# A change to a kernel

A Trainium2 kernel in Tile. Each change is traced through the code before it is run; then its result is given, and at the end why.

## The inputs

From the reference program:

~~~python
D_MODEL = 1024
BATCH = 1
SEQ = 2048
DEPTH = 2
N_MIXERS = 2
N_ATTN_LAYERS = (DEPTH + 1) // 2
N_REC_LAYERS = DEPTH // 2
HEAD_DIM = 64
N_HEADS = D_MODEL // HEAD_DIM
N_KV_HEADS = 2
GROUP = N_HEADS // N_KV_HEADS
ATTN_WIDTH = N_HEADS * HEAD_DIM
KV_WIDTH = N_KV_HEADS * HEAD_DIM
ATTN_IN = 2 * ATTN_WIDTH + 2 * KV_WIDTH
WINDOW = 128
ATTN_BLOCK = 128
ROPE_THETA = 500000.0
ROPE_DIM = HEAD_DIM // 4
REC_HEADS = 8
REC_KEY_DIM = 128
REC_VALUE_DIM = D_MODEL // REC_HEADS
FORGET_DIM = REC_HEADS * REC_KEY_DIM
REC_WIDTH = REC_HEADS * REC_VALUE_DIM
REC_IN = 2 * FORGET_DIM + 2 * REC_WIDTH
REC_CHUNK = 32
NORM_EPS = 1e-6
DEPTH_2 = 1
D_MIX = D_MODEL
GLA_HEADS = 4
GLA_DK = 64
GLA_DV = 128
GLA_KW = GLA_HEADS * GLA_DK
GLA_VW = GLA_HEADS * GLA_DV
GLA_GATE_RANK = 16
GLA_TAU = 16.0
GLA_CHUNK = 64
RWKV_HEAD = 64
RWKV_W = D_MIX - GLA_VW
RWKV_HEADS = RWKV_W // RWKV_HEAD
RWKV_DECAY_RANK = 64
RWKV_A_RANK = 64
RWKV_GN_EPS = 64e-5
GLA_IN = sum(GLA_SPLITS)
def setup_inputs(seed=0):
    out = dict(first_inputs(seed))
    for name, value in second_inputs(seed + 1).items():
        if name != "x":
            out[name + "_2"] = value
    return out
def setup_inputs(seed=0):
    import zlib
    import numpy as np
    out = dict(_drawn_inputs(seed))
    spreads = {}
    factors = {'attn_sinks': 5.612,
     'rec_gnorm_w': 3.957,
     'gla_gate_bias_2': 4.971,
     'gla_norm_w_2': 4.459,
     'rwkv_w_up_2': 4.257,
     'rwkv_a0_2': 6.77,
     'rwkv_k_k_2': 4.081,
     'rwkv_k_a_2': 3.382,
     'rwkv_ln_w_2': 4.76,
     'rwkv_ln_b_2': 22.312}
    for name, (base, spread) in spreads.items():
        noise = np.random.default_rng([zlib.crc32(name.encode()), seed]).standard_normal(out[name].shape)
        drawn = base * np.exp(spread * noise) if base else spread * noise
        out[name] = __import__('jax').numpy.asarray(drawn.astype(out[name].dtype))
    for name, factor in factors.items():
        out[name] = (out[name] * factor).astype(out[name].dtype)
    return out
~~~

## The kernel

This version passes the check below. Parts that the changes do not touch are left out, as marked.

~~~python
import math
from contextlib import ExitStack
import numpy as np
import concourse.bass as bass
import concourse.tile as tile
from concourse import mybir
from concourse._compat import with_exitstack
F32 = mybir.dt.float32
F32R = mybir.dt.float32r
BF16 = mybir.dt.bfloat16
I32 = mybir.dt.int32
AF = mybir.ActivationFunctionType
ALU = mybir.AluOpType
AX = mybir.AxisListType
PSUM = bass.MemoryType.PSUM
DRAM = bass.MemoryType.DRAM
P = 128
D = 1024
TQ = 512
MXB = 1
NK = D // P
EPS = 1e-6
GN_EPS = 64e-5
MASKED = -1e30
MAGIC = 12582912.0
EXPM05 = math.exp(-0.5)
def _two_pi_parts(n=5, bits=7):
    parts, rest = [], 2.0 * math.pi
    for _ in range(n - 1):
        step = 2.0 ** (math.floor(math.log2(rest)) - bits + 1)
        part = math.floor(rest / step) * step
        parts.append(part)
        rest -= part
    parts.append(rest)
    return parts
TWO_PI = _two_pi_parts()
def shape_constants():
# ... lines 38 to 52 left out
    lv[:, 0] = np.where(s == t, 0.5, 0.0)
    for n, m in enumerate((1, 2, 4, 8, 16)):
        pair = (s // (2 * m)) == (t // (2 * m))
        lv[:, n + 1] = pair & ((s // m) % 2 == 0) & ((t // m) % 2 == 1)
# ... lines 57 to 61 left out
    same = (i[:, None] // 64) == (i[None, :] // 64)
# ... lines 63 to 83 left out
def rec_stack(ctx: ExitStack, tc: tile.TileContext, A, out, T=2048, layers=(0, 1, 2)):
    nc = tc.nc
    NPH = T // TQ
    te, ve, se, ge, sy = nc.tensor, nc.vector, nc.scalar, nc.gpsimd, nc.sync
    cst = ctx.enter_context(tc.tile_pool(name="cst", bufs=1))
    pht = ctx.enter_context(tc.tile_pool(name="pht", bufs=1))
    pmg = ctx.enter_context(tc.tile_pool(name="pmg", bufs=8))
    pbc = ctx.enter_context(tc.tile_pool(name="pbc", bufs=2))
    prow = ctx.enter_context(tc.tile_pool(name="prow", bufs=2))
    pw = ctx.enter_context(tc.tile_pool(name="pw", bufs=2))
    mx = ctx.enter_context(tc.tile_pool(name="mx", bufs=MXB))
    sm = ctx.enter_context(tc.tile_pool(name="sm", bufs=4))
    st = ctx.enter_context(tc.tile_pool(name="st", bufs=1))
    psd = ctx.enter_context(tc.tile_pool(name="psd", bufs=2, space=PSUM))
    psm = ctx.enter_context(tc.tile_pool(name="psm", bufs=6, space=PSUM))
    drm = ctx.enter_context(tc.tile_pool(name="drm", bufs=1, space=DRAM))
    def const(name, shape, src, dt=F32):
        t = cst.tile(shape, dt, name=name)
        sy.dma_start(out=t, in_=src)
        return t
    def cload(name):
        return const(name, list(A["c_" + name].shape), A["c_" + name])
    ident = cload("ident")
    junk = cst.tile([P, D], BF16, name="junk")
    mhalf = cst.tile([P, 8], F32, name="mhalf")
    ge.memset(mhalf, -0.5)
    def col(name, src, n):
        return const(name, [P, n], src.rearrange("(k p) -> p k", p=P))
    def bcast(name, src, n):
        t = cst.tile([P, n], F32, name=name)
        sy.dma_start(out=t, in_=src.partition_broadcast(P))
        return t
    def ptile(name="ps"):
        return psm.tile([P, TQ], F32, tag="m", name=name)
    def rsqrt(dst, src, scale, eps, n):
        ve.tensor_scalar(dst, src, scale, eps, ALU.mult, ALU.add)
        ge.tensor_tensor(dst, dst, mhalf[:, :n], ALU.pow)
    def wload(pieces):
        wf = pw.tile([P, 4, 256], F32, tag="wf", bufs=2, name="wf")
        for psl, csl, src in pieces:
            sy.dma_start(out=wf[psl, :, csl], in_=src)
        hi = pw.tile([P, 4, 256], F32R, tag="wh", bufs=3, name="wh")
        lo = pw.tile([P, 4, 256], F32R, tag="wl", bufs=3, name="wl")
        se.copy(hi, wf)
        ge.tensor_tensor(lo, wf, hi.bitcast(F32), ALU.subtract)
        return hi, lo
    def whalf(w, half, c0):
        return wload([(slice(0, P), slice(0, 256), w[512 * half:512 * half + 512, c0:c0 + 256].rearrange("(k p) c -> p k c", p=P))])
    def wcols(w, c0):
        return [whalf(w, h, c0) for h in range(2)]
    def wtwo(w, c0, c1):
        return [wload([(slice(0, P), slice(P * j, P * j + P), w[512 * h:512 * h + 512, c:c + P].rearrange("(k p) c -> p k c", p=P))
                       for j, c in enumerate((c0, c1))]) for h in range(2)]
    TWO = [slice(0, P), slice(P, 2 * P)]
    def dense_ch(w, csl, hT):
        ps = psd.tile([P, TQ], F32, tag="d", name="psA")
        for k in range(NK):
            hi, lo = w[k // 4]
            xh, xl = hT[k]
            te.matmul(ps, lhsT=hi[:, k % 4, csl], rhs=xh, start=(k == 0), stop=False)
            te.matmul(ps, lhsT=hi[:, k % 4, csl], rhs=xl, start=False, stop=False)
            te.matmul(ps, lhsT=lo[:, k % 4, csl], rhs=xh, start=False, stop=(k == NK - 1))
        return ps
    def dense_tok(w, hT, j):
        ps = psd.tile([P, 2, 256], F32, tag="d", name="psB")
        nk = len(hT)
        for n in range(2):
            tok = slice(P * (2 * j + n), P * (2 * j + n) + P)
            for k in range(nk):
                hi, lo = w[k // 4]
                xh, xl = hT[k]
                te.matmul(ps[:, n], lhsT=xh[:, tok], rhs=hi[:, k % 4, :], start=(k == 0), stop=False)
                te.matmul(ps[:, n], lhsT=xh[:, tok], rhs=lo[:, k % 4, :], start=False, stop=False)
                te.matmul(ps[:, n], lhsT=xl[:, tok], rhs=hi[:, k % 4, :], start=False, stop=(k == nk - 1))
        return ps
    xs = {}
    def x_src(layer, i):
        if layer == layers[0]:
            return A["x"][0, P * i:P * i + P, :]
        return xs[layer, i]
    def x_dst(layer, i):
        if layer == layers[-1]:
            return out[0, P * i:P * i + P, :]
        t = drm.tile([P, D], F32, name=f"x{layer + 1}_{i}")
        xs[layer + 1, i] = t
        return t
    def bc_row(src, n=D, name="bc"):
        t = pbc.tile([P, n], F32, tag="bc", name=name)
        sy.dma_start(out=t, in_=src.partition_broadcast(P))
        return t
    def row_stat(x, name):
        ss = sm.tile([P, 1], F32, tag="ss", name="ss" + name)
        se.activation(out=junk, in_=x, func=AF.Square, accum_out=ss)
        rstd = sm.tile([P, 1], F32, tag="rstd", name="rstd" + name)
        rsqrt(rstd, ss, 1.0 / D, EPS, 1)
        return rstd
    def norm_in(layer, ph, wsrc):
        wb = bc_row(wsrc, name="prew")
        hi = pht.tile([P, NK, TQ], F32R, tag="hth", name="hth")
        lo = pht.tile([P, NK, TQ], F32R, tag="htl", name="htl")
        for n in range(4):
            r = prow.tile([P, D], F32, tag="x", bufs=2, name="xin")
            sy.dma_start(out=r, in_=x_src(layer, 4 * ph + n))
            rstd = row_stat(r, "i")
            ve.scalar_tensor_tensor(r, r, rstd, wb, ALU.mult, ALU.mult)
            for j in range(2):
                ps = ptile("psT").rearrange("p (k t) -> p k t", k=4)
                for k in range(4):
                    te.transpose(ps[:, k], r[:, P * (4 * j + k):P * (4 * j + k) + P], ident)
                h_ = hi[:, 4 * j:4 * j + 4, P * n:P * n + P]
                se.copy(h_, ps)
                ve.tensor_tensor(lo[:, 4 * j:4 * j + 4, P * n:P * n + P], ps, h_.bitcast(F32), ALU.subtract)
        return [(hi[:, k], lo[:, k]) for k in range(NK)]
    def merged_pair(src):
        hi = pmg.tile([P, TQ], F32R, tag="mg", name="mgh")
        lo = pmg.tile([P, TQ], F32R, tag="mg", name="mgl")
        se.copy(hi, src)
        ve.tensor_tensor(lo, src, hi.bitcast(F32), ALU.subtract)
        return hi, lo
    class OutProj:
        def __init__(self, layer, ph, wsrc, bias=None):
            self.layer, self.ph, self.wsrc, self.bias = layer, ph, wsrc, bias
            self.n = 0
        def half(self, mg):
            if self.n == 0:
                self.ys = [prow.tile([P, D], F32, tag="y", bufs=4, name="y") for _ in range(4)]
                bias = bc_row(self.bias, name="bout") if self.bias is not None else None
            for cb in range(4):
                csl = slice(256 * cb, 256 * cb + 256)
                w = [self.wsrc(self.n, csl)]
                for j in range(2):
                    ps = dense_tok(w, mg, j)
                    for n in range(2):
                        dst = self.ys[2 * j + n][:, csl]
                        if self.n:
                            ve.tensor_tensor(dst, ps[:, n], dst, ALU.add)
                        elif bias is not None:
                            ve.tensor_tensor(dst, ps[:, n], bias[:, csl], ALU.add)
                        else:
                            se.copy(dst, ps[:, n])
            self.n += 1
        def finish(self, post_w, final=False):
            layer, ph = self.layer, self.ph
            pb = bc_row(post_w, name="postw")
            for n in range(4):
                xr = prow.tile([P, D], F32, tag="x", bufs=2, name="xres")
                sy.dma_start(out=xr, in_=x_src(layer, 4 * ph + n))
                y = self.ys[n]
                if final:
                    ge.tensor_tensor(y, y, xr, ALU.add)
                rstd = row_stat(y, "o")
                ve.scalar_tensor_tensor(y, y, rstd, pb, ALU.mult, ALU.mult)
                if not final:
                    ge.tensor_tensor(y, y, xr, ALU.add)
                sy.dma_start(out=x_dst(layer, 4 * ph + n), in_=y)
    if 0 in layers:
        amask = cload("amask")
        rope_c = cload("rope")
        aw, awo = A["attn_w_in"][0], A["attn_w_out"][0]
        bq = cst.tile([P, 8], F32, name="bq")
        bz = cst.tile([P, 8], F32, name="bz")
        bkv = cst.tile([P, 2], F32, name="bkv")
        ab = A["attn_b_in"][0]
        for g in range(2):
            sy.dma_start(out=bq[64 * g:64 * g + 64, :], in_=ab[512 * g:512 * g + 512].rearrange("(p r) -> r p", r=64))
            sy.dma_start(out=bz[64 * g:64 * g + 64, :], in_=ab[1280 + 512 * g:1280 + 512 * g + 512].rearrange("(p r) -> r p", r=64))
        sy.dma_start(out=bkv, in_=ab[1024:1280].rearrange("(k p) -> p k", p=P))
        bzh = cst.tile([P, 8], F32, name="bzh")
        ve.tensor_scalar(bzh, bz, 0.5, None, ALU.mult)
        sink = cst.tile([P, 8, 2], F32, name="sink")
        for g in range(2):
            sy.dma_start(out=sink[:, :, g], in_=A["attn_sinks"][0, 8 * g:8 * g + 8].partition_broadcast(P))
    SWAP = [(i + 8 if i < 8 else i - 8) if i < 16 else i for i in range(32)]
    kv_prev = {}
    def rope_tables(ph):
        pi = mx.tile([P, TQ], I32, tag="a0", name="pi")
        sy.dma_start(out=pi, in_=A["positions"][0, TQ * ph:TQ * ph + TQ].partition_broadcast(P))
        ang = mx.tile([P, TQ], F32, tag="a3", name="ang")
        ve.tensor_copy(ang, pi)
        ve.tensor_scalar(ang, ang, rope_c[:, 0:1], None, ALU.mult)
        n = mx.tile([P, TQ], F32, tag="a2", name="nturn")
        ve.tensor_scalar(n, ang, 1.0 / (2.0 * math.pi), None, ALU.mult)
        ve.tensor_scalar(n, n, MAGIC, None, ALU.add)
        ve.tensor_scalar(n, n, MAGIC, None, ALU.subtract)
        for part in TWO_PI:
            ve.scalar_tensor_tensor(ang, n, -part, ang, ALU.mult, ALU.add)
        ve.tensor_scalar(ang, ang, 3.1415925, -3.1415925, ALU.min, ALU.max)
        ct = mx.tile([P, TQ], F32, tag="a7", name="ropec")
        sn = mx.tile([P, TQ], F32, tag="a1", name="ropes")
        se.activation(out=sn, in_=ang, func=AF.Sin)
        se.activation(out=ct, in_=ang, func=AF.Sin, scale=0.5)
        ve.tensor_scalar(sn, sn, rope_c[:, 1:2], None, ALU.mult)
        ve.tensor_tensor(ct, ct, ct, ALU.mult)
        ve.tensor_scalar(ct, ct, -2.0, 1.0, ALU.mult, ALU.add)
        return ct, sn
    def rope(dst, ps, bias, tabs):
        ct, sn = tabs
        raw = mx.tile([P, TQ], F32, tag="a3", name="qraw")
        se.activation(out=raw, in_=ps, func=AF.Identity, bias=bias)
        sh = mx.tile([P, TQ], F32, tag="a4", name="qsh")
        ve.stream_shuffle(sh, raw, SWAP)
        ge.tensor_tensor(sh, sh, sn, ALU.mult)
        ve.tensor_tensor(raw, raw, ct, ALU.mult)
        ve.tensor_tensor(dst, raw, sh, ALU.add)
    def w_pair(pr):
        return [wload([(slice(0, P), slice(P * j + 64 * g, P * j + 64 * g + 64),
                        aw[512 * h:512 * h + 512, c0:c0 + 64].rearrange("(k p) c -> p k c", p=P))
                       for j in range(2) for g in range(2) for c0 in [1280 * j + 512 * g + 64 * pr]]) for h in range(2)]
    def layer0(ph):
        hT = norm_in(0, ph, A["pre_norm_w"][0])
        tabs = rope_tables(ph)
        w = wcols(aw, 1024)
        if ph == 0:
            kv_prev["k"] = st.tile([P, P + TQ], F32, name="kT")
            kv_prev["v"] = st.tile([P, 5, P], F32, name="V0")
        kT, V = kv_prev["k"], kv_prev["v"]
        if ph:
            ve.tensor_copy(kT[:, :P], kT[:, TQ:])
            ve.tensor_copy(V[:, 0], V[:, 4])
        rope(kT[:, P:], dense_ch(w, slice(0, P), hT), bkv[:, 0:1], tabs)
        vT = mx.tile([P, TQ], F32, tag="a3", name="vT")
        se.activation(out=vT, in_=dense_ch(w, slice(P, 2 * P), hT), func=AF.Identity, bias=bkv[:, 1:2])
        ps = ptile("psV")
        for b in range(4):
            te.transpose(ps[:, P * b:P * b + P], vT[:, P * b:P * b + P], ident)
        se.copy(V[:, 1:].rearrange("p a b -> p (a b)"), ps)
        def wsrc(half, csl):
            return wload([(slice(64 * g, 64 * g + 64), slice(0, 256),
                           awo[512 * g + 256 * half:512 * g + 256 * half + 256, csl].rearrange("(k r) c -> r k c", r=64))
                          for g in range(2)])
        op = OutProj(0, ph, wsrc, A["attn_b_out"][0])
        for half in range(2):
            mg = []
            for pr in range(4 * half, 4 * half + 4):
                w = w_pair(pr)
                mg.append(attn_pair(ph, pr, w, hT, kT, V, tabs))
            op.half(mg)
        op.finish(A["post_norm_w"][0])
    def attn_pair(ph, pr, w, hT, kT, V, tabs):
        q = mx.tile([P, TQ], F32, tag="a5", name="q")
        rope(q, dense_ch(w, TWO[0], hT), bq[:, pr:pr + 1], tabs)
        S = [mx.tile([P, 2, 2, 2 * P], F32, tag=tag, name="S") for tag in ("v4", "g4")]
        m = sm.tile([P, 4, 2], F32, tag="mx", name="m")
        den = sm.tile([P, 4, 2], F32, tag="den", name="den")
        lead = [0 if (ph or b) else P for b in range(4)]
        for b2 in range(2):
            pss = [ptile("psS").rearrange("p (b k) -> p b k", b=2) for g in range(2)]
            for b in (2 * b2, 2 * b2 + 1):
                k0 = lead[b]
                for g in range(2):
                    te.matmul(pss[g][:, b % 2, k0:], lhsT=q[64 * g:64 * g + 64, P * b:P * b + P],
                              rhs=kT[64 * g:64 * g + 64, P * b + k0:P * b + 2 * P], start=True, stop=True)
            for b in (2 * b2, 2 * b2 + 1):
                k0 = lead[b]
                for g in range(2):
                    ve.tensor_tensor_reduce(out=S[b // 2][:, b % 2, g, k0:], in0=pss[g][:, b % 2, k0:], in1=amask[:, k0:], scale=0.125,
                                            scalar=sink[:, pr, g:g + 1], op0=ALU.add, op1=ALU.max, accum_out=m[:, b, g:g + 1])
        nm = sm.tile([P, 4, 2], F32, tag="nm", name="nm")
        ve.tensor_scalar(nm, m, -1.0, None, ALU.mult)
        es = sm.tile([P, 4, 2], F32, tag="es", name="es")
        ve.tensor_tensor(es, nm, sink[:, pr:pr + 1, :].to_broadcast([P, 4, 2]), ALU.add)
        se.activation(out=es, in_=es, func=AF.Exp)
        for b in range(4):
            for g in range(2):
                v = S[b // 2][:, b % 2, g, lead[b]:]
                se.activation(out=v, in_=v, func=AF.Exp, bias=nm[:, b, g:g + 1], accum_out=den[:, b, g:g + 1])
        ve.tensor_tensor(den, den, es, ALU.add)
        ve.reciprocal(den, den)
        po = ptile("psO")
        for b in range(4):
            k0 = lead[b]
            for g in range(2):
                ve.tensor_scalar(S[b // 2][:, b % 2, g, k0:], S[b // 2][:, b % 2, g, k0:], den[:, b, g:g + 1], None, ALU.mult)
            pt = ptile("psPT").rearrange("p (k g q) -> p k g q", k=2, g=2)
            kbs = [1] if k0 else [0, 1]
            for kb in kbs:
                for g in range(2):
                    te.transpose(pt[:, kb, g], S[b // 2][:, b % 2, g, P * kb:P * kb + P], ident)
            PT = mx.tile([P, 2, 2, P], F32, tag=f"a{2 + 4 * (b % 2)}", name="PT")
            if b % 2:
                se.copy(PT[:, kbs[0]:], pt[:, kbs[0]:])
            else:
                ve.tensor_copy(PT[:, kbs[0]:], pt[:, kbs[0]:])
            for kb in kbs:
                for g in range(2):
                    te.matmul(po[64 * g:64 * g + 64, P * b:P * b + P], lhsT=V[:, b + kb, 64 * g:64 * g + 64],
                              rhs=PT[:, kb, g], start=(kb == kbs[0]), stop=(kb == 1))
        psz = dense_ch(w, TWO[1], hT)
        tz = mx.tile([P, TQ], F32, tag="a0", name="tz")
        se.activation(out=tz, in_=psz, func=AF.Tanh, bias=bzh[:, pr:pr + 1], scale=0.5)
        ve.tensor_scalar(tz, tz, 0.5, 0.5, ALU.mult, ALU.add)
        ve.scalar_tensor_tensor(tz, psz, bz[:, pr:pr + 1], tz, ALU.add, ALU.mult)
        ve.tensor_tensor(tz, po, tz, ALU.mult)
        return merged_pair(tz)
    if 1 in layers:
        hmask = cload("hmask")
# ... lines 380 to 385 left out
        fs = cst.tile([P, 8], F32, name="fs")
        fb = cst.tile([P, 8], F32, name="fb")
        nfs = cst.tile([P, 8], F32, name="nfs")
        ve.tensor_tensor(l1, l1, l0, ALU.subtract)
        se.activation(out=fs, in_=l1, func=AF.Exp)
        se.activation(out=fb, in_=l1, func=AF.Exp, scale=-1.0)
        for t_ in (fs, fb):
            ve.tensor_scalar(t_, t_, 1.0, None, ALU.add)
            ve.reciprocal(t_, t_)
        ve.tensor_scalar(fs, fs, 0.5, None, ALU.mult)
        ve.tensor_tensor(fb, fb, fs, ALU.add)
        ve.tensor_scalar(nfs, fs, -1.0, None, ALU.mult)
    S1 = {}
    def layer1(ph):
        hT = norm_in(1, ph, A["pre_norm_w"][1])
        op = OutProj(1, ph, lambda half, csl: whalf(rwo, half, csl.start))
        mg = []
        for hp in range(4):
            wi = wcols(rw, 2048 + 256 * hp)
            V = mx.tile([P, 4, 256], F32, tag="v4", name="V1")
            for j in range(2):
                se.copy(V[:, 2 * j:2 * j + 2], dense_tok(wi, hT, j))
            heads = []
            for n in range(2):
                h = 2 * hp + n
                w = wtwo(rw, 1024 + P * h, P * h)
                psf = dense_ch(w, TWO[0], hT)
                s = mx.tile([P, TQ], F32, tag="a0", name="s")
                se.activation(out=s, in_=psf, func=AF.Tanh, scale=0.5)
                F = mx.tile([P, TQ], F32, tag="a1", name="F")
                KL = mx.tile([P, TQ], F32, tag="a2", name="KL")
                ve.tensor_scalar(F, s, fs[:, h:h + 1], fb[:, h:h + 1], ALU.mult, ALU.add)
                ve.tensor_scalar(KL, s, nfs[:, h:h + 1], fs[:, h:h + 1], ALU.mult, ALU.add)
                psq = dense_ch(w, TWO[1], hT)
                tq = mx.tile([P, TQ], F32, tag="a0", name="tq")
                se.activation(out=tq, in_=psq, func=AF.Tanh, scale=0.5)
                Q2 = mx.tile([P, TQ], F32, tag="a3", name="Q2")
                ve.scalar_tensor_tensor(Q2, tq, 1.0, psq, ALU.add, ALU.mult)
                QR = mx.tile([P, TQ], F32, tag="a4", name="QR")
                ve.scalar_tensor_tensor(QR, Q2, 0.5, F, ALU.mult, ALU.mult)
                heads.append(hgrn_head(ph, h, n, F, KL, Q2, QR, V))
            wz = wcols(rw, 3072 + 256 * hp)
            g = mx.tile([P, 4, 256], F32, tag="g4", bufs=1, name="g1")
            gate_tok(g, wz, hT, gw1)
            for n in range(2):
                po = heads[n]
                mt = mx.tile([P, 4, P], F32, tag="a5", name="mt")
                rstd = head_norm(po, 4, mt)
                for c in range(4):
                    ve.scalar_tensor_tensor(mt[:, c], po[:, c], rstd[:, c:c + 1], g[:, c, P * n:P * n + P], ALU.mult, ALU.mult)
                ps = ptile("psMT")
                for c in range(4):
                    te.transpose(ps[:, P * c:P * c + P], mt[:, c], ident)
                mg.append(merged_pair(ps))
            if hp % 2:
                op.half(mg)
                mg = []
        op.finish(A["post_norm_w"][1])
    def gate_tok(g, w, hT, gw, n=P):
        for j in range(2):
            ps = dense_tok(w, hT, j)
            tz = mx.tile([P, 2, 256], F32, tag="a0", name="tz1")
            se.activation(out=tz, in_=ps, func=AF.Tanh, scale=0.5)
            gv = g[:, 2 * j:2 * j + 2]
            ve.scalar_tensor_tensor(gv, tz, 1.0, ps, ALU.add, ALU.mult)
            if gw is not None:
                r = 512 // n
                ge.tensor_tensor(gv.rearrange("p a (b c) -> p (a b) c", c=n), gv.rearrange("p a (b c) -> p (a b) c", c=n),
                                 gw[:, None, :].to_broadcast([P, r, n]), ALU.mult)
    def hgrn_head(ph, h, n, F, KL, Q2, QR, V):
        psl = [ptile(f"psL{j}")[:, :384].rearrange("p (c l t) -> p c l t", c=2, l=6) for j in range(2)]
        def level(l, q):
            for c in range(4):
                for b in range(4):
                    sl = slice(P * c + 32 * b, P * c + 32 * b + 32)
                    te.matmul(psl[c // 2][32 * b:32 * b + 32, c % 2, l], lhsT=KL[:, sl], rhs=q[:, sl], start=True, stop=True)
        def blocks(t, m):
            return t.rearrange("p (n two m) -> p n two m", two=2, m=m)
        def grow(Tm, m, last=False):
            nb = TQ // (2 * m)
            tv = Tm.rearrange("p (n two) -> p n two", two=2)
            q = blocks(QR, m)[:, :, 1]
            ve.tensor_tensor(q, q, tv[:, :, 0:1].to_broadcast([P, nb, m]), ALU.mult)
            k = blocks(KL, m)[:, :, 0]
            ve.tensor_tensor(k, k, tv[:, :, 1:2].to_broadcast([P, nb, m]), ALU.mult)
            Tn = sm.tile([P, nb], F32, tag=f"T{m}", bufs=1, name=f"T{2 * m}")
            ge.tensor_tensor(Tn, tv[:, :, 0], tv[:, :, 1], ALU.mult)
            return Tn
# ... lines 474 to 488 left out
        dg = mx.tile([P, 4, 32], F32, tag="dg", name="dg")
        for j in range(2):
            lv = mx.tile([P, 2, 6, 32], F32, tag="a6", name="lv")
            ve.tensor_tensor(lv, psl[j], hmask[:, None].to_broadcast([P, 2, 6, 32]), ALU.mult)
            ve.tensor_reduce(out=dg[:, 2 * j:2 * j + 2], in_=lv.rearrange("p c l t -> p c t l"), axis=AX.X, op=ALU.add)
        AT = mx.tile([P, 4, P], F32, tag="a7", name="AT")
# ... lines 495 to 502 left out
        KT = mx.tile([P, 4, P], F32, tag="a3", name="KT")
# ... lines 504 to 509 left out
        for c in range(4):
            first = ph == 0 and c == 0
            te.matmul(po[:, c], lhsT=AT[:, c], rhs=V[:, c, vs], start=True, stop=first)
            if not first:
                te.matmul(po[:, c], lhsT=QR[:, P * c:P * c + P], rhs=S1[h], start=False, stop=True)
            if first:
                S1[h] = st.tile([P, P], F32, name=f"S1_{h}")
                ve.tensor_copy(S1[h], kv[:, c])
            else:
                ve.scalar_tensor_tensor(S1[h], S1[h], Tm[:, c:c + 1], kv[:, c], ALU.mult, ALU.add)
        return po
    def head_norm(po, n, junk):
        ss = sm.tile([P, n], F32, tag="hss", name="hss")
        for c in range(n):
            se.activation(out=junk[:, c], in_=po[:, c], func=AF.Square, accum_out=ss[:, c:c + 1])
        rstd = sm.tile([P, n], F32, tag="hrs", name="hrs")
        rsqrt(rstd, ss, 1.0 / P, EPS, n)
        return rstd
    if 2 in layers:
        w2, w2o = A["w_in_2"][0], A["w_out_2"][0]
        gmask, rmask, rlow = cload("gmask"), cload("rmask"), cload("rlow")
        off16, off32, bd16 = cload("off16"), cload("off32"), cload("bd16")
        ones64 = cload("ones64")
        scanm = cst.tile([P, TQ], BF16, name="scanm")
# ... lines 534 to 546 left out
        kah = cst.tile([P, 4], F32, name="kah")
        kab = cst.tile([P, 4], F32, name="kab")
        ve.tensor_scalar(kah, kac, 0.5, None, ALU.mult)
        ve.tensor_scalar(kab, kac, -0.5, 1.0, ALU.mult, ALU.add)
        wup = cst.tile([P, 512], F32, name="wup")
        sy.dma_start(out=wup[0:64], in_=A["rwkv_w_up_2"][0])
        sy.dma_start(out=wup[64:128], in_=A["rwkv_a_up_2"][0])
        rkc = col("rkc", A["rwkv_r_k_2"][0].rearrange("h r -> (h r)"), 4)
        lnw = col("lnw", A["rwkv_ln_w_2"][0], 4)
        lnb = col("lnb", A["rwkv_ln_b_2"][0], 4)
        carry = cst.tile([P, 13], F32, name="carry")
    S2 = {}
    S3 = {}
    def layer2(ph):
        hT = norm_in(2, ph, A["norm_w_2"][0])
        def mixed(name, ps, n, dst):
            u = mx.tile([P, TQ + 1], F32, tag="u", name="u")
            se.copy(u[:, 1:], ps)
            if ph:
                ge.tensor_copy(u[:, 0:1], carry[:, n:n + 1])
            else:
                ge.memset(u[:, 0:1], 0.0)
            ge.tensor_copy(carry[:, n:n + 1], u[:, TQ:])
            ge.tensor_tensor(dst, u[:, :TQ], u[:, 1:], ALU.subtract)
            ve.scalar_tensor_tensor(dst, dst, mu[:, n:n + 1], u[:, 1:], ALU.mult, ALU.add)
        op = OutProj(2, ph, lambda half, csl: whalf(w2o, half, csl.start))
        mg = []
        w = wtwo(w2, 1024, 3088)
        wa = mx.tile([P, TQ], F32, tag="wa", name="wa")
        mixed("wa", dense_ch(w, TWO[1], hT), 12, wa)
        se.activation(out=wa[0:64], in_=wa[0:64], func=AF.Tanh)
        psl = dense_ch(w, TWO[0], hT)
        glr = mx.tile([16, TQ], F32, tag="y", name="glr")
        se.copy(glr, psl[0:16])
        for gp in range(2):
            csl = slice(P * gp, P * gp + P)
            w = wtwo(w2, P * gp, 256 + P * gp)
            psg = ptile("psG")
            te.matmul(psg, lhsT=gup[:, csl], rhs=glr, start=True, stop=True)
            ab_ = mx.tile([P, TQ], F32, tag="a1", name="absu")
            se.activation(out=ab_, in_=psg, func=AF.Abs, bias=gbias[:, gp:gp + 1])
            se.activation(out=ab_, in_=ab_, func=AF.Exp, scale=-1.0)
            se.activation(out=ab_, in_=ab_, func=AF.Ln, bias=1.0)
            mn = mx.tile([P, TQ], F32, tag="a2", name="minu")
            ve.tensor_scalar(mn, psg, gbias[:, gp:gp + 1], 0.0, ALU.add, ALU.min)
            ve.tensor_tensor(mn, mn, ab_, ALU.subtract)
            b_ = mx.tile([P, TQ], F32, tag="a3", name="bcum")
            ve.tensor_tensor_scan(b_, scanm, mn, 0.0, op0=ALU.mult, op1=ALU.add)
            eb = mx.tile([P, TQ], F32, tag="a1", name="eb")
            en = mx.tile([P, TQ], F32, tag="a2", name="en")
            se.activation(out=eb, in_=b_, func=AF.Exp, scale=1.0 / 16.0)
            se.activation(out=en, in_=b_, func=AF.Exp, scale=-1.0 / 16.0)
            qi = mx.tile([P, TQ], F32, tag="a4", name="qi")
            ve.scalar_tensor_tensor(qi, dense_ch(w, TWO[0], hT), 0.125, eb, ALU.mult, ALU.mult)
            ki = mx.tile([P, TQ], F32, tag="a5", name="ki")
            ve.tensor_tensor(ki, dense_ch(w, TWO[1], hT), en, ALU.mult)
            dec = eb.rearrange("p (c t) -> p c t", t=64)[:, :, 63:64]
            ks = mx.tile([P, 8, 64], F32, tag="a6", name="ks")
            ve.tensor_tensor(ks, ki.rearrange("p (c t) -> p c t", t=64), dec.to_broadcast([P, 8, 64]), ALU.mult)
            wv = wcols(w2, 512 + 256 * gp)
            V = mx.tile([P, 4, 256], F32, tag="v4", name="V2")
            for j in range(2):
                se.copy(V[:, 2 * j:2 * j + 2], dense_tok(wv, hT, j))
            wg = wcols(w2, 1040 + 256 * gp)
            g = mx.tile([P, 4, 256], F32, tag="g4", bufs=1, name="g2")
            gate_tok(g, wg, hT, gw2)
# ... lines 613 to 616 left out
            kst = mx.tile([P, 4, P], F32, tag="a7", name="kst")
            se.copy(kst.rearrange("p a b -> p (a b)"), ps)
            AT = [mx.tile([P, 4, P], F32, tag=f"a{2 + n}", name="AT2") for n in range(2)]
# ... lines 620 to 632 left out
            for i in range(4):
                for n in range(2):
                    te.matmul(po[n][:, i], lhsT=AT[n][:, i], rhs=V[:, i, P * n:P * n + P], start=True, stop=True)
                for c in range(2):
                    t0 = P * i + 64 * c
                    if ph or i or c:
                        for n in range(2):
                            te.matmul(po[n][64 * c:64 * c + 64, i], lhsT=qi[64 * n:64 * n + 64, t0:t0 + 64],
                                      rhs=S2[gp][64 * n:64 * n + 64, :], start=False, stop=True, skip_group_check=True)
                        ve.scalar_tensor_tensor(S2[gp], S2[gp], dec[:, 2 * i + c], kv[c][:, i], ALU.mult, ALU.add)
                    else:
                        S2[gp] = st.tile([P, P], F32, name=f"S2_{gp}")
                        ve.tensor_copy(S2[gp], kv[c][:, i])
            for n in range(2):
                mt = mx.tile([P, 4, P], F32, tag="a6", name="mtg")
                rstd = head_norm(po[n], 4, mt)
                for i in range(4):
                    ve.scalar_tensor_tensor(mt[:, i], po[n][:, i], rstd[:, i:i + 1], g[:, i, P * n:P * n + P], ALU.mult, ALU.mult)
                ps = ptile("psMT2")
                for i in range(4):
                    te.transpose(ps[:, P * i:P * i + P], mt[:, i], ident)
                mg.append(merged_pair(ps))
        op.half(mg)
        mg = []
        for hp in range(4):
            mg.append(delta_pair(ph, hp, hT, mixed, wa))
        op.half(mg)
        op.finish(A["final_norm_w_2"], final=True)
    def delta_pair(ph, hp, hT, mixed, wa):
        csl = slice(P * hp, P * hp + P)
        def big(tag, name, shape=(P, TQ)):
            return mx.tile(list(shape), F32, tag=tag, name=name)
        zr = big("zr", "zr", (P, 2, TQ))
        r, k, v = zr[:, 1], big("r0", "k"), big("r1", "v")
        w = wtwo(w2, 1552 + P * hp, 2064 + P * hp)
        mixed(f"r{hp}", dense_ch(w, TWO[0], hT), hp, r)
        mixed(f"k{hp}", dense_ch(w, TWO[1], hT), 4 + hp, k)
        w = wtwo(w2, 2576 + P * hp, 3216 + P * hp)
        mixed(f"v{hp}", dense_ch(w, TWO[0], hT), 8 + hp, v)
        psg = dense_ch(w, TWO[1], hT)
        gate = big("rg", "gate")
        se.activation(out=gate, in_=psg, func=AF.Tanh, scale=0.5)
        ve.scalar_tensor_tensor(gate, gate, 1.0, psg, ALU.add, ALU.mult)
        ps = ptile("psW")
        te.matmul(ps, lhsT=wup[0:64, csl], rhs=wa[0:64], start=True, stop=True)
        z = zr[:, 0]
        se.activation(out=z, in_=ps, func=AF.Tanh, bias=w0h[:, hp:hp + 1], scale=0.5)
        ve.tensor_scalar(z, z, -0.5 * EXPM05, -0.5 * EXPM05, ALU.mult, ALU.add)
        wi = big("r2", "wi")
# ... lines 682 to 684 left out
        W = big("r3", "W")
        se.activation(out=W, in_=wi, func=AF.Exp)
        se.activation(out=wi, in_=wi, func=AF.Exp, scale=-1.0)
        ps = ptile("psAa")
        te.matmul(ps, lhsT=wup[64:128, csl], rhs=wa[64:128], start=True, stop=True)
        a = big("r4", "a")
        se.activation(out=a, in_=ps, func=AF.Tanh, bias=a0h[:, hp:hp + 1], scale=0.5)
        kk = big("r5", "kk")
        se.activation(out=kk, in_=k, func=AF.Copy, scale=kkc[:, hp:hp + 1])
        sq = big("r6", "sq")
        se.activation(out=sq, in_=kk, func=AF.Square)
# ... lines 696 to 698 left out
        rn2 = sm.tile([P, 4, 2], F32, tag="rn2", name="rn2")
        ve.tensor_scalar(rn2.rearrange("p i n -> p (i n)"), ps, 1e-24, None, ALU.max)
        ve.reciprocal(rn2, rn2)
        kf = big("r6", "kf")
        ve.tensor_scalar(kf, a, kah[:, hp:hp + 1], kab[:, hp:hp + 1], ALU.mult, ALU.add)
        ve.tensor_tensor(k, k, kf, ALU.mult)
        ve.tensor_scalar(a, a, 0.5, 0.5, ALU.mult, ALU.add)
        ve.scalar_tensor_tensor(z, kk, -1.0, z, ALU.mult, ALU.mult)
        rk_ = big("r6", "rk_")
        ve.scalar_tensor_tensor(rk_, r, rkc[:, hp:hp + 1], k, ALU.mult, ALU.mult)
        ve.tensor_tensor(r, r, W, ALU.mult)
        WC = sm.tile([P, 8, 1], F32, tag="WC", name="WC")
# ... lines 711 to 715 left out
        ve.tensor_tensor(kt, k, wi, ALU.mult)
        for e, src, dst in ((ge, bt, kk), (ve, kt, k)):
            e.tensor_tensor(dst.rearrange("p (c t) -> p c t", t=64), src.rearrange("p (c t) -> p c t", t=64),
                            WC.to_broadcast([P, 8, 64]), ALU.mult)
        M = big("r3", "M", (P, 4, 2, 64))
# ... lines 721 to 730 left out
        CH = 64 * 128 + 64
        md = drm.tile([8 * CH], F32, tag="md", bufs=2, name="md")
        for c in range(2):
            sy.dma_start(out=bass.AP(md.tensor, md.offset + c * CH, [[128, 64], [2 * CH, 4], [1, 128]]),
                         in_=M[64 * c:64 * c + 64].rearrange("p i h t -> p i (h t)"))
        Mb = big("Mb", "Mb", (64, 16, 16))
        for n in range(2):
            sy.dma_start(out=Mb[32 * n:32 * n + 32], in_=bass.AP(md.tensor, md.offset + 64 * n, [[16 * 128 + 16, 32], [128, 16], [1, 16]]))
        X, pr = big("X", "X", (64, 16, 16)), big("pr", "pr", (64, 16, 16))
        xf = X.rearrange("p j t -> p (j t)")
# ... lines 741 to 747 left out
        xd = drm.tile([2, 64 * 256], F32, tag="xd", bufs=2, name="xd")
        sy.dma_start(out=xd[0].rearrange("(p f) -> p f", p=64), in_=X.rearrange("p j t -> p (j t)"))
        sy.dma_start(out=xd[1].rearrange("(p f) -> p f", p=64), in_=Tt.rearrange("p j t -> p (j t)"))
        XT = big("XT", "XT", (P, 2, 8, 16))
        for j in range(2):
            sy.dma_start(out=XT[:, j], in_=xd[j].rearrange("(q p f) -> p q f", p=P, f=16))
        y = big("y", "y", (P, 4, P))
        for i in range(4):
            delta_tile(ph, hp, i, zr, bt, kt, kk, k, v, M, XT, WC, rn2, y)
        ps = ptile("psMT3")
        for i in range(4):
# ... lines 759 to 761 left out
        yc = big("r6", "yc")
        se.activation(out=yc, in_=ps, func=AF.Identity, bias=lnb[:, hp:hp + 1], scale=lnw[:, hp:hp + 1])
        ve.tensor_tensor(v, pb, v, ALU.mult)
        ge.tensor_tensor(yc, yc, v, ALU.add)
        ve.scalar_tensor_tensor(gate, yc, 0.5, gate, ALU.mult, ALU.mult)
        return merged_pair(gate)
    def delta_tile(ph, hp, i, zr, bt, kt, bh, kh, v, M, XT, WC, rn2, y):
        csl = slice(P * hp, P * hp + P)
        tok = slice(P * i, P * i + P)
        H2 = [slice(0, 64), slice(64, 128)]
        ps = ptile("psTk").rearrange("p (f c) -> p f c", f=4)
        for f, src in enumerate((zr[:, 0, tok], bh[:, tok], kh[:, tok], v[:, tok])):
            te.transpose(ps[:, f], src, ident)
        tk = mx.tile([P, 4, P], F32, tag="tk", name="tk")
        for n in range(2):
# ... lines 777 to 779 left out
        AK = mx.tile([P, 2, 2, P], F32, tag="AK", name="AK")
# ... lines 781 to 792 left out
        RB = mx.tile([P, 2, P], F32, tag="RB", name="RB")
        for n in range(2):
            ve.tensor_tensor(RB[:, n].rearrange("p (c t) -> p c t", c=2), pk[n][:, 2:3].to_broadcast([P, 2, 64]), rmask[:, 1], ALU.mult)
        X0 = mx.tile([P, 2, P], F32, tag="X0", name="X0")
        T0 = mx.tile([P, 2, P], F32, tag="T0", name="T0")
# ... lines 798 to 801 left out
        for l in range(2):
            Mo = mx.tile([P, 2, P], F32, tag="Mo", name="Mo")
# ... lines 804 to 808 left out
            U = mx.tile([P, 2, P], F32, tag="U", name="U")
# ... lines 810 to 813 left out
            nx = mx.tile([P, 2, P], F32, tag=("Xn", "X0")[l], name="Xn")
            ve.tensor_tensor(nx, px, cur, ALU.add)
            cur = nx
            if l == 0:
# ... lines 818 to 820 left out
                curT = mx.tile([P, 2, P], F32, tag="T0", name="Tn")
# ... lines 822 to 825 left out
        ZV = mx.tile([P, 2, 64], F32, tag="ZV", name="ZV")
# ... lines 827 to 831 left out
        G = mx.tile([P, P], F32, tag="G", name="G")
# ... lines 833 to 836 left out
        SA = mx.tile([P, 2, 64], F32, tag="SA", name="SA")
# ... lines 838 to 840 left out
        for c in range(2):
            t0 = P * i + 64 * c
            first = ph == 0 and i == 0 and c == 0
            if not first:
                S = S3[hp]
                for n in range(2):
                    te.matmul(ph_[n][H2[c]], lhsT=G[H2[n], H2[c]], rhs=S[H2[n]], start=False, stop=True, skip_group_check=True)
                for n in range(2):
                    te.matmul(pY[n][H2[c]], lhsT=zr[H2[n], 1, t0:t0 + 64], rhs=S[H2[n]], start=False, stop=True,
                              skip_group_check=True)
            for n in range(2):
                ve.tensor_copy(SA[H2[c], n], ph_[n][H2[c]])
            pS = ptile("psSt")[:, :64]
            for n in range(2):
                te.matmul(pS[H2[n]], lhsT=tk[H2[c], 2, H2[n]], rhs=vt[H2[c], H2[n]], start=True, stop=False)
            for n in range(2):
                te.matmul(pS[H2[n]], lhsT=tk[H2[c], 1, H2[n]], rhs=SA[H2[c], n], start=False, stop=True)
            if first:
                S3[hp] = st.tile([P, 64], F32, name=f"S3_{hp}")
                ve.tensor_copy(S3[hp], pS)
            else:
                ve.scalar_tensor_tensor(S, S, WC[:, 2 * i + c], pS, ALU.mult, ALU.add)
        mv = sm.tile([P, 2, 2], F32, tag="mv", name="mv")
        rstd = sm.tile([P, 2], F32, tag="grs", name="grs")
        for n in range(2):
            te.matmul(pY[n], lhsT=RB[:, n], rhs=SA[:, n], start=False, stop=True, skip_group_check=True)
            s6 = sm.tile([P, 6], F32, tag="s6", name="s6")
            ve.bn_stats(out=s6, in_=pY[n])
            ve.bn_aggr(out=mv[:, n], in_=s6)
        rsqrt(rstd, mv[:, :, 1], 1.0, GN_EPS, 2)
        for n in range(2):
            ve.tensor_scalar(y[:, i, H2[n]], pY[n], mv[:, n, 0:1], rstd[:, n:n + 1], ALU.subtract, ALU.mult)
    run = {0: layer0, 1: layer1, 2: layer2}
    order = sorted(((2 * n + ph, -n, ph, l) for n, l in enumerate(layers) for ph in range(NPH)))
    for _, _, ph, l in order:
        run[l](ph)
_INS = ["x", "positions", "pre_norm_w", "post_norm_w", "attn_w_in", "attn_b_in", "attn_sinks", "attn_w_out", "attn_b_out",
        "rec_w_in", "rec_lb_logits", "rec_gnorm_w", "rec_w_out", "norm_w_2", "w_in_2", "gla_gate_up_2", "gla_gate_bias_2",
        "gla_norm_w_2", "rwkv_mu_2", "rwkv_w0_2", "rwkv_w_up_2", "rwkv_a0_2", "rwkv_a_up_2", "rwkv_k_k_2", "rwkv_k_a_2",
        "rwkv_r_k_2", "rwkv_ln_w_2", "rwkv_ln_b_2", "w_out_2", "final_norm_w_2"]
def kernel(**inputs):
    import concourse.bacc as bacc
    from concourse.bass_utils import run_bass_kernel_spmd
    nc = bacc.Bacc("TRN2", target_bir_lowering=False, num_devices=1)
    arrays, args = {}, {}
    def add(key, name, a):
        a = np.ascontiguousarray(a)
        arrays[name] = a
        args[key] = nc.dram_tensor(name, a.shape, mybir.dt.from_np(a.dtype), kind="ExternalInput").ap()
# ... lines 890 to 893 left out
    out = nc.dram_tensor("out_0_dram", (1, 2048, D), F32, kind="ExternalOutput").ap()
# ... lines 895 to 899 left out
~~~

## The check

Each version is built for the chip and then run in the instruction-level simulator with its race detector on. The run must end, and the outputs must be finite and agree with the reference within bounds. A version can fail by a data race, a semaphore race, a deadlock, NaN or inf, wrong values, a read of memory that it has not written, or a refusal by the build. The simulator fills memory that was never written with NaN and refuses most reads of bytes that still belong to an earlier tile. Tile gives a tile its slot at its first write; tiles of one tag take their slots in the order in which the code first writes them, while other ready work may be reordered; a deadlock over slots is found when the kernel is built.

## Change 1, to the kernel above

~~~diff
--- before.py
+++ after.py
@@ -204,13 +204,13 @@
         def __init__(self, layer, ph, wsrc, bias=None):
             self.layer, self.ph, self.wsrc, self.bias = layer, ph, wsrc, bias
             self.n = 0
-        def half(self, mg):
+        def half(self, mg, rows):
             if self.n == 0:
                 self.ys = [prow.tile([P, D], F32, tag="y", bufs=4, name="y") for _ in range(4)]
                 bias = bc_row(self.bias, name="bout") if self.bias is not None else None
             for cb in range(4):
                 csl = slice(256 * cb, 256 * cb + 256)
-                w = [self.wsrc(self.n, csl)]
+                w = [self.wsrc(rows, csl)]
                 for j in range(2):
                     ps = dense_tok(w, mg, j)
                     for n in range(2):
@@ -289,8 +289,7 @@
         return [wload([(slice(0, P), slice(P * j + 64 * g, P * j + 64 * g + 64),
                         aw[512 * h:512 * h + 512, c0:c0 + 64].rearrange("(k p) c -> p k c", p=P))
                        for j in range(2) for g in range(2) for c0 in [1280 * j + 512 * g + 64 * pr]]) for h in range(2)]
-    def layer0(ph):
-        hT = norm_in(0, ph, A["pre_norm_w"][0])
+    def layer0(ph, hT):
         tabs = rope_tables(ph)
         w = wcols(aw, 1024)
         if ph == 0:
@@ -317,8 +316,9 @@
             for pr in range(4 * half, 4 * half + 4):
                 w = w_pair(pr)
                 mg.append(attn_pair(ph, pr, w, hT, kT, V, tabs))
-            op.half(mg)
-        op.finish(A["post_norm_w"][0])
+            if half == 0:
+                op.half(mg, 0)
+        return op, [(mg, 1)], A["post_norm_w"][0]
     def attn_pair(ph, pr, w, hT, kT, V, tabs):
         q = mx.tile([P, TQ], F32, tag="a5", name="q")
         rope(q, dense_ch(w, TWO[0], hT), bq[:, pr:pr + 1], tabs)
@@ -396,8 +396,7 @@
         ve.tensor_tensor(fb, fb, fs, ALU.add)
         ve.tensor_scalar(nfs, fs, -1.0, None, ALU.mult)
     S1 = {}
-    def layer1(ph):
-        hT = norm_in(1, ph, A["pre_norm_w"][1])
+    def layer1(ph, hT):
         op = OutProj(1, ph, lambda half, csl: whalf(rwo, half, csl.start))
         mg = []
         for hp in range(4):
@@ -437,14 +436,14 @@
                 for c in range(4):
                     te.transpose(ps[:, P * c:P * c + P], mt[:, c], ident)
                 mg.append(merged_pair(ps))
-            if hp % 2:
-                op.half(mg)
+            if hp == 1:
+                op.half(mg, 0)
                 mg = []
-        op.finish(A["post_norm_w"][1])
+        return op, [(mg, 1)], A["post_norm_w"][1]
     def gate_tok(g, w, hT, gw, n=P):
         for j in range(2):
             ps = dense_tok(w, hT, j)
-            tz = mx.tile([P, 2, 256], F32, tag="a0", name="tz1")
+            tz = mx.tile([P, 2, 256], F32, tag="a7", name="tz1")
             se.activation(out=tz, in_=ps, func=AF.Tanh, scale=0.5)
             gv = g[:, 2 * j:2 * j + 2]
             ve.scalar_tensor_tensor(gv, tz, 1.0, ps, ALU.add, ALU.mult)
@@ -557,8 +556,7 @@
         carry = cst.tile([P, 13], F32, name="carry")
     S2 = {}
     S3 = {}
-    def layer2(ph):
-        hT = norm_in(2, ph, A["norm_w_2"][0])
+    def layer2(ph, hT):
         def mixed(name, ps, n, dst):
             u = mx.tile([P, TQ + 1], F32, tag="u", name="u")
             se.copy(u[:, 1:], ps)
@@ -570,14 +568,15 @@
             ge.tensor_tensor(dst, u[:, :TQ], u[:, 1:], ALU.subtract)
             ve.scalar_tensor_tensor(dst, dst, mu[:, n:n + 1], u[:, 1:], ALU.mult, ALU.add)
         op = OutProj(2, ph, lambda half, csl: whalf(w2o, half, csl.start))
-        mg = []
         w = wtwo(w2, 1024, 3088)
         wa = mx.tile([P, TQ], F32, tag="wa", name="wa")
         mixed("wa", dense_ch(w, TWO[1], hT), 12, wa)
         se.activation(out=wa[0:64], in_=wa[0:64], func=AF.Tanh)
         psl = dense_ch(w, TWO[0], hT)
-        glr = mx.tile([16, TQ], F32, tag="y", name="glr")
+        glr = mx.tile([16, TQ], F32, tag="a0", name="glr")
         se.copy(glr, psl[0:16])
+        mgd = [delta_pair(ph, hp, hT, mixed, wa) for hp in range(4)]
+        mg = []
         for gp in range(2):
             csl = slice(P * gp, P * gp + P)
             w = wtwo(w2, P * gp, 256 + P * gp)
@@ -652,12 +651,7 @@
                 for i in range(4):
                     te.transpose(ps[:, P * i:P * i + P], mt[:, i], ident)
                 mg.append(merged_pair(ps))
-        op.half(mg)
-        mg = []
-        for hp in range(4):
-            mg.append(delta_pair(ph, hp, hT, mixed, wa))
-        op.half(mg)
-        op.finish(A["final_norm_w_2"], final=True)
+        return op, [(mg, 0), (mgd, 1)], A["final_norm_w_2"]
     def delta_pair(ph, hp, hT, mixed, wa):
         csl = slice(P * hp, P * hp + P)
         def big(tag, name, shape=(P, TQ)):
@@ -871,9 +865,21 @@
         for n in range(2):
             ve.tensor_scalar(y[:, i, H2[n]], pY[n], mv[:, n, 0:1], rstd[:, n:n + 1], ALU.subtract, ALU.mult)
     run = {0: layer0, 1: layer1, 2: layer2}
-    order = sorted(((2 * n + ph, -n, ph, l) for n, l in enumerate(layers) for ph in range(NPH)))
-    for _, _, ph, l in order:
-        run[l](ph)
+    norm_w = [A["pre_norm_w"][0], A["pre_norm_w"][1], A["norm_w_2"][0]]
+    order = [(l, ph) for _, _, ph, l in sorted((2 * n + ph, -n, ph, l) for n, l in enumerate(layers) for ph in range(NPH))]
+    hT = norm_in(*order[0], norm_w[order[0][0]])
+    for n, (l, ph) in enumerate(order):
+        op, halves, post_w = run[l](ph, hT)
+        if n + 1 < len(order) and order[n + 1] != (l + 1, ph):
+            hT = norm_in(*order[n + 1], norm_w[order[n + 1][0]])
+            early = True
+        else:
+            early = False
+        for mg, rows in halves:
+            op.half(mg, rows)
+        op.finish(post_w, final=l == layers[-1] and l == 2)
+        if n + 1 < len(order) and not early:
+            hT = norm_in(*order[n + 1], norm_w[order[n + 1][0]])
 _INS = ["x", "positions", "pre_norm_w", "post_norm_w", "attn_w_in", "attn_b_in", "attn_sinks", "attn_w_out", "attn_b_out",
         "rec_w_in", "rec_lb_logits", "rec_gnorm_w", "rec_w_out", "norm_w_2", "w_in_2", "gla_gate_up_2", "gla_gate_bias_2",
         "gla_norm_w_2", "rwkv_mu_2", "rwkv_w0_2", "rwkv_w_up_2", "rwkv_a0_2", "rwkv_a_up_2", "rwkv_k_k_2", "rwkv_k_a_2",
~~~

### Trace

1. The diff in order.
 - `half(self, mg, rows)`: the weight half comes from `rows`; `self.n` still chooses between writing and adding into `ys`. Touches tags "y", "bc", "wf"/"wh"/"wl", "d".
 - `layer0(ph, hT)`: takes `hT`, runs half 0 inside, returns half 1 as `[(mg, 1)]`. Tag "mg".
 - `layer1(ph, hT)`: the same, with the half at `hp == 1` run inside.
 - `gate_tok`: `tz1` moves from tag "a0" to "a7".
 - `layer2(ph, hT)`: `glr` moves from "y" to "a0" in pool `mx`; the four `delta_pair` calls move ahead of the `gp` loop into `mgd`; returns `[(mg, 0), (mgd, 1)]`.
 - Driver: the next `norm_in` may come before the deferred halves and `finish`. Tags "hth", "htl", "x", "bc", and DRAM tiles `x{l}_{i}`.

2. `rows` against `self.n`. In layer 0, `op.half(mg, 0)` is called with n=0, then the driver calls rows=1 with n=1: the same weights as before. Layer 1 has its half 0 at hp=1, its half 1 from the driver. Layer 2 calls rows 0 with `mg` and then rows 1 with `mgd`. The GLA heads keep rows 0..511 and the RWKV heads 512..1023, since `whalf(w2o, half, ...)` takes `512 * half`. The values match. `bias` is a local set only when n==0 and read only when n==0; the branch `if self.n` comes first, so n=1 never touches it.

3. Order of phases. The sort keys `(2n+ph, -n, ph, l)` give, as (l, ph): (0,0), (0,1), (1,0), (0,2), (1,1), (0,3), (2,0), (1,2), (2,1), (1,3), (2,2), (2,3). `order[n + 1] != (l + 1, ph)` holds at every one of the eleven transitions, so every `norm_in` goes early. Could an early one read an `xs` entry not yet made by `finish`?
 - (0,1) then (1,0): needs layer 0 phase 0, finished one entry earlier.
 - (0,2) then (1,1): needs layer 0 phase 1, finished.
 - (0,3) then (2,0): needs layer 1 phase 0, the third entry, finished.
 - (2,0) then (1,2): needs layer 0 phase 2, finished.
 - (1,3) then (2,2): needs layer 1 phase 2, finished.
 - (2,2) then (2,3): needs layer 1 phase 3, finished.
 The remaining ones, (1,2) to (2,1) and (2,1) to (1,3), need layer 1 phase 1 and layer 0 phase 3, both finished. `x_src` therefore finds its key and the DRAM tile has a writer each time.

4. `hT` with one slot. `pht` has bufs=1, so the early `norm_in` writes "hth" and "htl" only after the current layer's last reader. The deferred `op.half` reads `mg` and output weights, never `hT`; all `dense_ch`/`dense_tok(..., hT, ...)` calls lie inside `run[l]`. The new tile therefore waits only for instructions earlier in the code.

5. "x" and "bc". `norm_in` uses r in "x" (2 slots), each read by transposes at once; `finish` uses the same tag later in code. "bc" has 2 slots: `prew` is read in `norm_in`, then `bout` (if n==0) and `postw`. In layer 0 `bout` is consumed in the half run inside. Every holder's readers precede the next claim but one. `ys` has four slots in "y" of `prow`, which `norm_in` does not claim, and the next OutProj writes its first y only after `finish` has stored the old ones.

6. `tz1` in "a7". In layer 1, "a7" holds `AT` of `hgrn_head`, whose printed readers are the `po` matmuls before `gate_tok`. In layer 2, `kst` takes "a7" after `gate_tok` in the same `gp` trip. Each shape is 2048 bytes per partition. No overlap of lifetimes appears in the printed lines.

7. `glr` in "a0". It is written before the deltas and read by the `psg` matmul in both `gp` trips, so it holds the sole "a0" slot through `delta_pair` and the loop. Printed `delta_pair` tags are "zr", "r0" to "r6", "rg", "X", "pr", "XT", "y" and the like; none is "a0". The printed `gp` body no longer uses "a0" since `tz1` left it. Lines 613 to 616, 620 to 632 and parts of `delta_pair` and `delta_tile` are left out, so this stays unchecked there. Leaving "y" frees that tag for `y` of `delta_pair`, which would otherwise have been needed while `glr` was live.

8. Tag "mg". The pool is `pmg` with `bufs=8`, and no hunk changes it. `merged_pair` makes two tiles of tag "mg", `mgh` and `mgl`. How many are live at once?
 - Layer 0: half 0 gives 4 pairs, 8 tiles, consumed by `op.half(mg, 0)` before half 1 makes its 8. At most 8 needed; the deferred set is read by the driver before the next layer makes any.
 - Layer 1: hp 0 and 1 give 8 tiles, consumed; hp 2 and 3 give 8 more, deferred. The same count.
 - Layer 2: `mgd = [delta_pair(...) for hp in range(4)]` makes 4 pairs, 8 tiles. Nothing reads them inside `layer2`. Then `gp` 0 and 1, with n 0 and 1, run `mg.append(merged_pair(ps))` four times: tiles 9 to 16.

9. Can tiles 9 to 16 get slots? Tile 9 is first written by `se.copy(hi, src)` at gp=0, n=0. All 8 slots belong to `mgd`, whose readers are the `dense_tok(w, mg, j)` matmuls of `op.half(mgd, 1)`. Those come after `op.half(mg, 0)` in `for mg, rows in halves`.

10. Could the scheduler reorder `op.half(mgd, 1)` ahead of the `mg` tiles? Its matmuls write `psB` in tag "d" of `psd`, two slots, and tiles of one tag are first written in code order. The `psB` tiles of `op.half(mg, 0)` come first: 4 `cb` times 2 `j`, eight of them. The first needs `xh` of `mg[0]`, which is tile 9. So the first `psB` of `mgd` waits for `psB` of `mg`, which waits for tile 9, which waits for a release by the matmuls of `mgd`. The cycle closes. A second chain confirms it: with n=1 the add `ve.tensor_tensor(dst, ps[:, n], dst, ALU.add)` reads `ys` that only the `mg` half writes, and two "d" slots hold no more than two of the eight `mgd` tiles before those adds must run. `mgd`'s release needs all eight.

11. Is there an escape in the old form? It ran `op.half(mg)` between the GLA pairs and the delta pairs, so 8 slots were just enough. The change removes that read between the two groups. The fault is met at entry seven, (2,0), and on every schedule, since it rests on slot counts and on code order, not timing.

12. Weighing. Phase order, `hT`, `rows`, "a7" and "x" close. "a0" closes on the printed lines. What remains is certain: layer 2 needs 16 tiles of a tag with 8 slots, with the first 8 read only after work that needs the other 8. The forecast is a slot deadlock, found when the kernel is built.

Verdict before the run: it deadlocks (chance of passing: 3 in 100).

### Result

The version deadlocked.

~~~text
DeadlockException: Deadlock detected!
Tile X_25783 (needed by I-25785, InstMemset from kernel.py::735) is waiting for a slot of tag 'X' (without tag= or offset=, a tile's tag is its name) of pool 'mx' (bufs=1); all of that tag's slots are held by X_25024.
Tile mgh_19879 (needed by I-19881, InstTensorCopy from kernel.py::200) is waiting for a slot of tag 'mg' of pool 'pmg' (bufs=8); all of that tag's slots are held by mgh_17200, mgh_17956, mgh_18712, mgh_19468, mgl_17201, mgl_17957, mgl_18713, mgl_19469.
Tile wh_20616 (needed by I-20618, InstTensorCopy from kernel.py::127) is waiting for a slot of tag 'wh' (without tag= or offset=, a tile's tag is its name) of pool 'pw' (bufs=3); all of that tag's slots are held by wh_20436, wh_20496, wh_20556.
Tile wf_20734 (needed by I-20735, InstDMACopy from kernel.py::124) is waiting for a slot of tag 'wf' (without tag= or offset=, a tile's tag is its name) of pool 'pw' (bufs=2); all of that tag's slots are held by wf_20614, wf_20674.
Tile xres_20936 (needed by I-20937, InstDMACopy from kernel.py::230) is waiting for a slot of tag 'x' of pool 'prow' (bufs=2); all of that tag's slots are held by xres_20916, xres_20926.
Tile postw_24676 (needed by I-24677, InstDMACopy from kernel.py::172) is waiting for a slot of tag 'bc' of pool 'pbc' (bufs=2); all of that tag's slots are held by postw_20914, prew_24344.
If the tiles on a line above must be live at the same time, raise bufs= for their tag or give some of them another tag.
  line 901, in kernel: with tile.TileContext(nc) as tc:
~~~

## Trying a fix

Steps 8 to 10 found it: mgh_19879 waits in pmg (bufs=8) behind four mgh and four mgl tiles of mgd. The repair must read mgd before the GLA pairs; running half 1 inside layer2 needs no extra SBUF and keeps the GLA half deferred.

~~~diff
--- before.py
+++ after.py
@@ -577,4 +577,5 @@
         se.copy(glr, psl[0:16])
         mgd = [delta_pair(ph, hp, hT, mixed, wa) for hp in range(4)]
+        op.half(mgd, 1)
         mg = []
         for gp in range(2):
@@ -652,5 +653,5 @@
                     te.transpose(ps[:, P * i:P * i + P], mt[:, i], ident)
                 mg.append(merged_pair(ps))
-        return op, [(mg, 0), (mgd, 1)], A["final_norm_w_2"]
+        return op, [(mg, 0)], A["final_norm_w_2"]
     def delta_pair(ph, hp, hT, mixed, wa):
         csl = slice(P * hp, P * hp + P)
~~~

Each group of eight "mg" tiles now meets its readers before the next group is written, in all three layers. The rows=1 half writes `ys` first and the rows=0 half adds to it, so the sum keeps its two terms. The "y" slots of prow are claimed earlier, yet after the previous `finish`. Left-out lines could still want "a0" while `glr` lives, but the failed build reached the first GLA pair without such a wait, so that risk is small. Chance of passing: 90 in 100.

The patched version passed the check.

The pass confirms that `bufs=8` suffices once `op.half(mgd, 1)` runs in `layer2`; the patched version was not run on a chip. The patch cures the fault for the check, but takes that half back from behind the early `norm_in`. "The repair must read mgd before the GLA pairs" is too strong: a second tag or `bufs=16` also breaks the cycle, if SBUF has room. That was not tried.

## Why change 1 failed

The rule is the check's: tiles of one tag are first written in code order, and a tile that finds its slots full waits for the last uses of one of the tiles in them, and the build deadlocks if for each of those tiles such a use depends on the waiting tile. Before the change, `op.half(mg)` stood between the GLA pairs and the delta pairs and released the slots.

On a chip. The build stops while the instructions are being ordered, so no program exists and nothing reaches a chip.

The trace in hindsight. Steps 8 to 10 decided it, and the first try's pass agrees with them.

Step 3's list is incomplete at "The remaining ones, (1,2) to (2,1) and (2,1) to (1,3)". Six of eleven transitions were listed above it, so five remain. The other three, (0,0) to (0,1), (1,0) to (0,2) and (1,1) to (0,3), read `A["x"]` and need no `xs` key, so its finding stands.

Step 7 left "a0" unchecked on the left-out lines. The message names no "a0" tile, and the patched version keeps `glr` there and passes, which settles that doubt for this check.

Step 8's "Nothing reads them inside `layer2`" skips the subtraction in `merged_pair`, which reads each `mgh` there. The last readers remain the matmuls of step 9, so its count stands.

To carry over. When a change delays the readers of one group of tiles past the making of another group of the same tag, count both groups together against `bufs=`, and follow which reader must run before the first slot is released.
